# A change to a kernel

A Trainium2 kernel in Tile for eight cores. Each change is traced through the code before it is run; then its result is given, and at the end why.

## The inputs

From the reference program:

~~~python
D_MODEL = 1024
BATCH = 1
SEQ = 1024
DEPTH = 1
HEAD_DIM = 64
SWA_Q_HEADS = 8
SWA_KV_HEADS = 2
SWA_GROUP = SWA_Q_HEADS // SWA_KV_HEADS
WINDOW = 128
SWA_BLOCK = 128
DIFF_HEADS = 4
DIFF_QBLOCK = 128
ROPE_THETA = 10000.0
N_EXPERTS = 32
TOP_K = 4
D_FF = D_MODEL
SWIGLU_LIMIT = 7.0
SWIGLU_ALPHA = 1.702
MOE_BLOCK = 128
RMS_EPS = 1e-5
SWA_Q_W = SWA_Q_HEADS * HEAD_DIM
SWA_KV_W = SWA_KV_HEADS * HEAD_DIM
DIFF_QK_W = DIFF_HEADS * 2 * HEAD_DIM
DIFF_V_W = DIFF_HEADS * 2 * HEAD_DIM
IN_SPLITS = (SWA_Q_W, SWA_KV_W, SWA_KV_W, DIFF_QK_W, DIFF_QK_W, DIFF_V_W, D_MODEL, D_MODEL)
IN_WIDTH = sum(IN_SPLITS)
kernel_name = "hybrid_swa_sink_diffattn_gated_moe"
_drawn_inputs = setup_float32
def setup_float32(seed: int = 0) -> dict:
    key = jax.random.key(0)
    ks = jax.random.split(key, 22)
    n = lambda k, shape, s: jax.random.normal(k, shape, jnp.float32) * s
    L, D, E, F = DEPTH, D_MODEL, N_EXPERTS, D_FF
    return {
        "x": n(ks[0], (BATCH, SEQ, D), 1.0),
        "attn_norm_g": 1.0 + n(ks[1], (L, D), 0.01),
        "w_in": n(ks[2], (L, D, IN_WIDTH), D ** -0.5),
        "b_in": n(ks[3], (L, IN_WIDTH), 0.02),
        "swa_sinks": n(ks[4], (L, SWA_Q_HEADS), 0.5),
        "diff_lambda_q1": n(ks[5], (L, HEAD_DIM), 0.1),
        "diff_lambda_k1": n(ks[6], (L, HEAD_DIM), 0.1),
        "diff_lambda_q2": n(ks[7], (L, HEAD_DIM), 0.1),
        "diff_lambda_k2": n(ks[8], (L, HEAD_DIM), 0.1),
        "diff_subln_g": 1.0 + n(ks[9], (L, 2 * HEAD_DIM), 0.01),
        "w_swa_out": n(ks[10], (L, SWA_Q_W, D), SWA_Q_W ** -0.5),
        "w_diff_out": n(ks[11], (L, DIFF_V_W, D), DIFF_V_W ** -0.5),
        "w_o": n(ks[12], (L, D, D), D ** -0.5),
        "ffn_norm_g": 1.0 + n(ks[13], (L, D), 0.01),
        "router_w": n(ks[14], (L, D, E), D ** -0.5),
        "router_b": n(ks[15], (L, E), 0.01),
        "w1": n(ks[16], (L, E, D, 2 * F), D ** -0.5),
        "b1": n(ks[17], (L, E, 2 * F), 0.01),
        "w2": n(ks[18], (L, E, F, D), F ** -0.5),
        "b2": n(ks[19], (L, E, D), 0.01),
        "final_norm_g": 1.0 + n(ks[20], (D,), 0.01),
    }
def setup_float32(seed=0):
    import zlib
    import numpy as np
    out = dict(_drawn_inputs(seed))
    spreads = {}
    factors = {'swa_sinks': 7.391,
     'diff_lambda_q1': 29.08,
     'diff_subln_g': 7.894,
     'b1': 8.0,
     'b2': 46.537,
     'final_norm_g': 200.0,
     'ffn_norm_g': 2.922,
     'router_b': 8.872}
    for name, (base, spread) in spreads.items():
        noise = np.random.default_rng([zlib.crc32(name.encode()), seed]).standard_normal(out[name].shape)
        drawn = base * np.exp(spread * noise) if base else spread * noise
        out[name] = __import__('jax').numpy.asarray(drawn.astype(out[name].dtype))
    for name, factor in factors.items():
        out[name] = (out[name] * factor).astype(out[name].dtype)
    return out
def setup_inputs():
    return {k: jnp.asarray(v).astype(jnp.bfloat16) for k, v in setup_float32(0).items()}
~~~

## The kernel

This version passes the check below. Parts that the changes do not touch are left out, as marked.

~~~python
import math
import ml_dtypes
import numpy as np
import concourse.bass as bass
from concourse import mybir
F32 = mybir.dt.float32
BF16 = mybir.dt.bfloat16
FP16 = mybir.dt.float16
U32 = mybir.dt.uint32
I32 = mybir.dt.int32
ACT = mybir.ActivationFunctionType
ALU = mybir.AluOpType
AX = mybir.AxisListType
SEQ = 1024
D = 1024
NT = 8
EPS = 1e-5
NE = 8
NEG = -1.0e30
GROUPS = [list(range(8))]
def input_shard_spec():
    ax = ("core_a", "core_b", "hbm")
    return {
        "x": (None, ax, None),
        "w1": (None, ax[:2], None, None),
        "b1": (None, ax[:2], None),
        "w2": (None, ax[:2], ax[2], None),
    }
def _tables():
    pos = np.arange(SEQ, dtype=np.float32)
    inv = 10000.0 ** (-np.arange(0, 64, 2, dtype=np.float32) / 64)
    ang = pos[:, None] * inv[None, :].astype(np.float32)
    c, s = np.cos(ang).T, np.sin(ang).T
    c64 = np.concatenate([c, c], 0)
    s64 = np.concatenate([-s, s], 0)
    tab = np.stack([np.concatenate([c64, c64], 0), np.concatenate([s64, s64], 0)], 1)
    return tab.astype(np.float16)
def _consts():
    i = np.arange(128)
    ident = np.eye(128)
    perm = np.zeros((128, 128))
    for m in range(128):
        g, r = divmod(m, 64)
        perm[g * 64 + (r + 32) % 64, m] = 1.0
    tri = (i[:, None] < i[None, :]).astype(np.float64)
    ones = np.ones((128, 128))
    iota = np.broadcast_to(np.arange(128)[None, :], (128, 128))
    return np.concatenate([ident, perm, tri, ones, iota], 1).astype(np.float16)
def _masks():
    i = np.arange(128)
    mprev = np.where(i[None, :] > i[:, None], 0.0, NEG)
    mcur = np.where(i[None, :] <= i[:, None], 0.0, NEG)
    return np.concatenate([mprev, mcur, mcur.T, mprev.T, np.full((128, 128), NEG)], 1).astype(ml_dtypes.bfloat16)
def _f_consts():
    p = np.arange(128)[:, None]
    thr = np.broadcast_to(np.array([128.0 * j for j in range(NT)] + [1e9])[None, :], (128, NT + 1))
    tokid = np.arange(NT)[None, :] * 128 + p
    return np.concatenate([thr, tokid, p, SEQ + p, -(SEQ + p)], 1).astype(np.float32)
def kernel(tc, ins, outs):
    nc = tc.nc
# ... lines 61 to 69 left out
    hdram = nc.dram_tensor("h_all", [SEQ, D], FP16)
    ydram = nc.dram_tensor("y_part", [SEQ + 128, D], BF16)
    from contextlib import ExitStack
    with ExitStack() as stk:
# ... lines 74 to 78 left out
        def psA():
            return psp[0].tile([128, 1024], F32, name="psA", tag="A", bufs=nbuf["A"])
        def psB():
            return psp[0].tile([128, 1024], FP16, name="psB", tag="B", bufs=nbuf["B"])
        def psB32():
            return psp[0].tile([128, 512], F32, name="psB", tag="B", bufs=nbuf["B"])
        def psC(shape):
            return psp[0].tile(shape, F32, name="psC", tag="C", bufs=nbuf["C"])
        def dep(i, on):
            if on is not None:
                tc.add_manual_dep(i.ins, on.ins.name, mybir.DependencyInfo(mybir.DependencyClass.Sync, mybir.DependencyReason.DATA), reason="prefetch order")
            return i
        fstk = stk.enter_context(ExitStack())
        mp = fstk.enter_context(tc.sbuf_pool(name="mix", bufs=1, side="right"))
# ... lines 93 to 95 left out
        xl = mp.tile([128, D], BF16, name="xl")
        nc.sync.dma_start(out=xl[:], in_=x_d)
        cst = cp.tile([128, 5 * 128], FP16, name="cst")
# ... lines 99 to 102 left out
        ones = cst[:, 384:512]
        iota = cst[:, 512:640]
        gat = ap.tile([128, D], BF16, name="gat")
        nc.scalar.dma_start(out=gat[:], in_=ins["attn_norm_g"][0].partition_broadcast(128))
        def wcols(off, n):
            return w_in[:, bass.ds(off, n)].rearrange("(k p) c -> p k c", p=128)
        wq = ap.tile([128, 8, 128], BF16, name="wq")
        wkk = ap.tile([128, 8, 128], BF16, name="wkk")
        wvg = ap.tile([128, 8, 448], BF16, name="wvg")
# ... lines 112 to 115 left out
        mhalf = cp.tile([128, 8], F32, name="mhalf")
        nc.vector.memset(mhalf[:], -0.5)
        x2 = cp.tile([128, D], F32, name="x2")
        gall = cp.tile([128, NT, 32], F32, name="gall")
        pows = []
        def rstd_of(pool, ssq, n, width, name):
            v = pool.tile([128, width], F32, name=name + "v")
            nc.vector.tensor_scalar(v[:], ssq, 1.0 / n, EPS, op0=ALU.mult, op1=ALU.add)
            r = pool.tile([128, width], F32, name=name + "r")
            pows.append(nc.gpsimd.tensor_tensor(r[:], v[:], mhalf[:, 0:width], op=ALU.pow))
            return r
        sqn = wk.tile([128, D], BF16, name="sqn", tag="sqn", bufs=1)
        ssn = wk.tile([128, 1], F32, name="ssn", tag="ssn", bufs=1)
# ... lines 129 to 131 left out
        bqk = ap.tile([128, 2], BF16, name="bqk")
        bcol = b_in.rearrange("a b -> b a")
        with nc.allow_non_contiguous_dma(reason="tiny bias columns"):
            dep(nc.gpsimd.dma_start(out=bqk[0:64, 0:1], in_=bcol[bass.ds(768 + pid * 64, 64), :]), after_r1)
            dep(nc.gpsimd.dma_start(out=bqk[64:128, 0:1], in_=bcol[bass.ds(pid * 64, 64), :]), after_r1)
            dep(nc.gpsimd.dma_start(out=bqk[0:64, 1:2], in_=bcol[bass.ds(1280 + pid * 64, 64), :]), after_r1)
            dep(nc.gpsimd.dma_start(out=bqk[64:128, 1:2], in_=bcol[bass.ds(512 + (pid // 4) * 64, 64), :]), after_r1)
        bvg = ap.tile([1, 448], BF16, name="bvg")
# ... lines 140 to 143 left out
        hm = ap.tile([128, 8, 128], FP16, name="hm")
        hA = ap.tile([128, NT, 8, 128], FP16, name="hA")
        tp = psB()
        for h in range(2):
            hs = slice(h * 512, (h + 1) * 512)
            xn = wk.tile([128, 512], FP16, name="xn", tag="xn")
# ... lines 150 to 152 left out
            nc.scalar.copy(hm[:].rearrange("p k c -> p (k c)")[:, hs], tp[:, hs])
        with tc.collective(replica_groups=GROUPS, shared_outs=[hA[:]], sems=2) as cc:
            incs = []
            for h in range(2):
# ... lines 157 to 160 left out
        mark = ap.tile([128, 1], FP16, name="mark")
        after_ag = nc.vector.tensor_copy(mark[:], hA[:, 7, 7, 127:128])
        bqf = ap.tile([128, 2], F32, name="bqf")
        dep(nc.vector.tensor_scalar(bqf[:, 0:1], bqk[:, 0:1], 0.125, None, op0=ALU.mult), after_ag)
        dep(nc.vector.tensor_copy(bqf[:, 1:2], bqk[:, 1:2]), after_ag)
        tab = ap.tile([128, 2, SEQ], FP16, name="tab")
# ... lines 167 to 171 left out
        msk = ap.tile([128, 5 * 128], BF16, name="msk")
# ... lines 173 to 176 left out
        sink = ap.tile([128, 1], BF16, name="sink")
        dep(nc.gpsimd.dma_start(out=sink[:], in_=ins["swa_sinks"][0, bass.ds(pid, 1)].partition_broadcast(128)), after_ag)
        lamv = mp.tile([128, 4, 64], BF16, name="lamv")
        for i, k in enumerate(("diff_lambda_q1", "diff_lambda_q2", "diff_lambda_k1", "diff_lambda_k2")):
            dep(nc.gpsimd.dma_start(out=lamv[:, i, :], in_=ins[k][0].partition_broadcast(128)), after_ag)
        fc = cp.tile([128, 2 * NT + 4], F32, name="fc")
# ... lines 183 to 188 left out
        sinkf = ap.tile([128, 1], F32, name="sinkf")
# ... lines 190 to 193 left out
        after = [after_ag]
        def big(**kw):
            i = nc.sync.dma_start(**kw)
            dep(i, pend[-2] if len(pend) >= 2 else after[0])
            pend.append(i)
            return i
        def load_expert(pool, key, slot, row=None, ld=big):
            w1t[key] = pool.tile([128, 8, 1024], BF16, name=f"w1_{key}", tag=f"w1_{slot}")
            w2t[key] = pool.tile([128, 4, 1024], BF16, name=f"w2_{key}", tag=f"w2_{slot}")
# ... lines 203 to 213 left out
        wo = mp.tile([128, 8, D], BF16, name="wo")
        wsd = mp.tile([128, 8, D], BF16, name="wsd")
# ... lines 216 to 219 left out
        gsub = mp.tile([128, 128], BF16, name="gsub")
        dep(nc.gpsimd.dma_start(out=gsub[:], in_=ins["diff_subln_g"][0].partition_broadcast(128)), after_ag)
        gfin = cp.tile([128, D], BF16, name="gfin")
        dep(nc.gpsimd.dma_start(out=gfin[:], in_=ins["final_norm_g"][:].partition_broadcast(128)), after_ag)
        rwb = mp.tile([128, 8, 32], BF16, name="rwb")
        dep(nc.gpsimd.dma_start(out=rwb[:], in_=ins["router_w"][0].rearrange("(k p) c -> p k c", p=128)), after_ag)
        rb = mp.tile([128, 32], BF16, name="rb")
        dep(nc.gpsimd.dma_start(out=rb[:], in_=ins["router_b"][0].partition_broadcast(128)), after_ag)
        zt = ap.tile([128, 1, D], BF16, name="zt")
# ... lines 229 to 240 left out
        for i in range(2):
            pa = pas[i]
            q0 = ap.tile([128, SEQ], FP16, name=f"q0_{i}", tag="q0")
            qr = ap.tile([128, SEQ], FP16, name=f"qr_{i}")
            pr = psA()
            for h in range(2):
# ... lines 247 to 249 left out
                ta = wk.tile([128, 512], FP16, name="ta", tag="ta")
                nc.vector.tensor_tensor(ta[:], q0[:, hs], tab[:, 0, hs], op=ALU.mult)
                tb = wk.tile([128, 512], FP16, name="tb", tag="tb")
                nc.vector.tensor_tensor(tb[:], pr[:, hs], tab[:, 1, hs], op=ALU.mult)
                nc.vector.tensor_tensor(qr[:, hs], ta[:], tb[:], op=ALU.add)
            qk.append(qr)
        qT, kT = qk
        qx = ap.tile([65, SEQ], FP16, name="qx")
        kx = ap.tile([65, SEQ], FP16, name="kx")
# ... lines 259 to 261 left out
        V = ap.tile([128, NT, 194], FP16, name="V")
        nc.gpsimd.memset(V[:, :, 128:129], 1.0)
        nc.gpsimd.memset(V[:, :, 193:194], 1.0)
        sgs = ap.tile([128, NT, 256], FP16, name="sgs")
        sgr = mp.tile([128, NT, 256], FP16, name="sgr")
        lam_init = 0.8 - 0.6 * math.exp(0.0)
        nm = ap.tile([128, 16], F32, name="nm")
        def vg(t):
            pv = psC([128, 448])
            for k in range(8):
                nc.tensor.matmul(pv[:], lhsT=hA[:, t, k, :], rhs=wvg[:, k, :], start=(k == 0), stop=False)
            nc.tensor.matmul(pv[:], lhsT=ones[0:1, :], rhs=bvg[:], start=False, stop=True)
            nc.vector.tensor_copy(V[:, t, 0:128], pv[:, 0:128])
            nc.vector.tensor_copy(V[:, t, 129:193], pv[:, 128:192])
            nc.scalar.activation(sgs[:, t, :], pv[:, 192:448], ACT.Sigmoid)
        def maxima(n):
            kn = (n + 1) * 128
            S = psA()
# ... lines 280 to 297 left out
        for t in range(NT):
            if t + 1 < NT:
                maxima(t + 1)
            vg(t)
        with tc.collective(replica_groups=GROUPS, shared_outs=[sgr[:]], sems=1) as cc:
            (rs_,) = cc.sems
            inc = cc.remote_dma_broadcast_einops(sgr[:], sgs[:], remote_sem=rs_, rearrange="R P S F -> S P R F")
            cc.wait_inc(rs_, inc, acquire=[sgr[:]])
        nmb = ap.tile([128, 16], BF16, name="nmb")
        nmz = ap.tile([128, 8, 65], FP16, name="nmz")
# ... lines 308 to 310 left out
        nmr = ap.tile([1, SEQ], BF16, name="nmr")
# ... lines 312 to 321 left out
        es = ap.tile([128, 8], F32, name="es")
        nc.scalar.activation(es[:], nmb[:, 8:16], ACT.Exp, bias=sinkf[:, 0:1])
        snd = ap.tile([128, NT, 192], FP16, name="snd")
        rcv = mp.tile([128, NT, 192], FP16, name="rcv")
        one1 = ones[0:1, :]
        PT, PT2 = [], []
        for j in range(NT):
            q0_, w_ = j * 128, (NT - j) * 128
            S = psA()
# ... lines 331 to 335 left out
            P = ap.tile([128, w_], FP16, name=f"PT{j}")
# ... lines 337 to 343 left out
            P = ap.tile([128, w2_], FP16, name=f"PS{j}")
# ... lines 345 to 354 left out
            if u == 1:
                nn = slice(n - 1, n + 1)
                den = wk.tile([128, 2, 2], F32, name="den", tag="den")
                nc.vector.tensor_copy(den[:, :, 0], po[:, :, 128])
                nc.vector.tensor_tensor(den[:, :, 1], po[:, :, 193], es[:, nn], op=ALU.add)
                nc.vector.reciprocal(den[:], den[:])
                nc.vector.tensor_tensor(snd[:, nn, 0:128], po[:, :, 0:128], den[:, :, 0:1].to_broadcast([128, 2, 128]), op=ALU.mult)
                nc.vector.tensor_tensor(snd[:, nn, 128:192], po[:, :, 129:193], den[:, :, 1:2].to_broadcast([128, 2, 64]), op=ALU.mult)
        with tc.collective(replica_groups=GROUPS, shared_outs=[rcv[:]], sems=1) as cc:
            (rs_,) = cc.sems
            inc = cc.remote_dma_broadcast_einops(rcv[:], snd[:], remote_sem=rs_, rearrange="R P S F -> S P R F")
# ... lines 366 to 371 left out
        mark2 = mq.tile([128, 1], FP16, name="mark2")
        after_a2a = nc.vector.tensor_copy(mark2[:], rcv[:, 7, 191:192])
        gff = mq.tile([128, D], BF16, name="gff")
        dep(nc.gpsimd.dma_start(out=gff[:], in_=ins["ffn_norm_g"][0].partition_broadcast(128)), after_a2a)
        b1r = mq.tile([NE, 1024], BF16, name="b1r")
        for i in range(2):
            dep(nc.gpsimd.dma_start(out=b1r[:, i * 512 : (i + 1) * 512], in_=ins["b1"][0][:, bass.ds(i * 1024 + half * 512, 512)]), after_a2a)
        b2s = mq.tile([32, D], BF16, name="b2s")
        dep(nc.gpsimd.dma_start(out=b2s[:], in_=ins["b2"][0]), after_a2a)
        wp2a = stk.enter_context(tc.sbuf_pool(name="wexp3", bufs=1, reuse_waits="tile"))
        after[0] = after_a2a
# ... lines 383 to 385 left out
        lp = mq.tile([128, 2, 64], F32, name="lp")
        nc.vector.tensor_tensor(lp[:], lamv[:, 0:2, :], lamv[:, 2:4, :], op=ALU.mult)
        ls = mq.tile([128, 2], F32, name="ls")
        nc.vector.tensor_reduce(ls[:], lp[:], axis=AX.X, op=ALU.add)
        le = mq.tile([128, 2], F32, name="le")
        nc.scalar.activation(le[:], ls[:], ACT.Exp)
        nlam = mq.tile([128, 1], F32, name="nlam")
        nc.vector.tensor_tensor(nlam[:], le[:, 1:2], le[:, 0:1], op=ALU.subtract)
        nc.vector.tensor_scalar(nlam[:], nlam[:], -lam_init, None, op0=ALU.add)
        gs8 = mq.tile([128, 128], F32, name="gs8")
        nc.vector.tensor_scalar(gs8[:], gsub[:], 1.0 - lam_init, None, op0=ALU.mult)
        b1f = cp.tile([128, 8, NE], F32, name="b1f")
        b1h = mq.tile([NE, 1024], F32, name="b1h")
        nc.vector.tensor_copy(b1h[:], b1r[:])
        identf = mq.tile([NE, NE], F32, name="identf")
        nc.vector.tensor_copy(identf[:], ident[0:NE, 0:NE])
        tpb = psA()
        for j in range(8):
            nc.tensor.transpose(tpb[:, j * NE : (j + 1) * NE], b1h[:, j * 128 : (j + 1) * 128], identf[:])
        nc.vector.tensor_copy(b1f[:].rearrange("p j e -> p (j e)"), tpb[:, 0 : 8 * NE])
        nc.vector.tensor_scalar(b1f[:, 4:8, :], b1f[:, 4:8, :], 1.0, None, op0=ALU.add)
        rd = rcv[:].rearrange("p (h c) f -> p h c f", c=2)
        ob = mq.tile([128, 4, 128], F32, name="ob")
        nc.vector.scalar_tensor_tensor(ob[:], rd[:, :, 1, 0:128], nlam[:, 0:1], rd[:, :, 0, 0:128], op0=ALU.mult, op1=ALU.add)
        osw = mq.tile([128, 512], FP16, name="osw")
        nc.vector.tensor_copy(osw[:].rearrange("p (r f) -> p r f", r=8), rcv[:, :, 128:192])
        obq = mq.tile([128, 128], F32, name="obq", tag="obq", bufs=2)
        oss = mq.tile([128, 4], F32, name="oss")
        for h in range(4):
            nc.scalar.activation(obq[:], ob[:, h, :], ACT.Square, accum_out=oss[:, h : h + 1])
        orr = rstd_of(mq, oss[:], 128, 4, "on")
        obn = mq.tile([128, 4, 128], FP16, name="obn")
        for h in range(4):
            nc.vector.scalar_tensor_tensor(obn[:, h, :], ob[:, h, :], orr[:, h : h + 1], gs8[:], op0=ALU.mult, op1=ALU.mult)
        tp = psB()
        for j in range(4):
            nc.tensor.transpose(tp[:, j * 128 : (j + 1) * 128], osw[:, j * 128 : (j + 1) * 128], ident)
        oT = mq.tile([128, 1024], FP16, name="oT")
        nc.scalar.copy(oT[:, 0:512], tp[:, 0:512])
        tp = psB()
        for j in range(4):
            nc.tensor.transpose(tp[:, j * 128 : (j + 1) * 128], obn[:, j, :], ident)
        nc.scalar.copy(oT[:, 512:1024], tp[:, 0:512])
        mT = mq.tile([128, 1024], FP16, name="mT")
        for h in range(2):
            hs = slice(h * 512, (h + 1) * 512)
            rr_ = slice(4 * h, 4 * h + 4)
            pya = psA()
            for i in range(2):
                for k in range(4):
                    nc.tensor.matmul(pya[:, i * 512 : (i + 1) * 512], lhsT=oT[:, i * 512 + k * 128 : i * 512 + (k + 1) * 128], rhs=wsd[:, 4 * i + k, hs], start=(k == 0), stop=(k == 3))
            m1 = mq.tile([128, 4, 128], F32, name="m1", tag="m1", bufs=2)
            nc.vector.tensor_tensor(m1[:], pya[:, 0:512].rearrange("p (r f) -> p r f", r=4), sgr[:, rr_, 0:128], op=ALU.mult)
            m2 = mq.tile([128, 4, 128], F32, name="m2", tag="m2", bufs=2)
            nc.vector.tensor_tensor(m2[:], pya[:, 512:1024].rearrange("p (r f) -> p r f", r=4), sgr[:, rr_, 128:256], op=ALU.mult)
            mb_ = mq.tile([128, 4, 128], FP16, name="mb_", tag="mb_", bufs=2)
            nc.vector.tensor_tensor(mb_[:], m1[:], m2[:], op=ALU.add)
            tp = psB()
            for k in range(4):
                nc.tensor.transpose(tp[:, k * 128 : (k + 1) * 128], mb_[:, k, :], ident)
            nc.scalar.copy(mT[:, hs], tp[:, 0:512])
        po = psA()
        ss2 = mq.tile([128, 2], F32, name="ss2")
        sq = mq.tile([128, D], BF16, name="sq")
        for h in range(2):
            hs = slice(h * 512, (h + 1) * 512)
            for k in range(8):
                nc.tensor.matmul(po[:, hs], lhsT=mT[:, k * 128 : (k + 1) * 128], rhs=wo[:, k, hs], start=(k == 0), stop=(k == 7))
            nc.vector.tensor_tensor(x2[:, hs], po[:, hs], xl[:, hs], op=ALU.add)
            nc.scalar.activation(sq[:, hs], x2[:, hs], ACT.Square, accum_out=ss2[:, h : h + 1])
        ssx = mq.tile([128, 1], F32, name="ssx")
        nc.vector.tensor_tensor(ssx[:], ss2[:, 0:1], ss2[:, 1:2], op=ALU.add)
        r2 = rstd_of(mq, ssx[:], D, 1, "n2")
        h2b = mq.tile([128, D], FP16, name="h2b")
        h2T = mq.tile([128, D], FP16, name="h2T")
        pl = psC([128, 32])
        tp = psB()
        for h in range(2):
            hs = slice(h * 512, (h + 1) * 512)
            nc.vector.scalar_tensor_tensor(h2b[:, hs], x2[:, hs], r2[:, 0:1], gff[:, hs], op0=ALU.mult, op1=ALU.mult)
            for k in range(4 * h, 4 * h + 4):
                nc.tensor.transpose(tp[:, k * 128 : (k + 1) * 128], h2b[:, k * 128 : (k + 1) * 128], ident)
            nc.scalar.copy(h2T[:, hs], tp[:, hs])
        for k in range(8):
            nc.tensor.matmul(pl[:], lhsT=h2T[:, k * 128 : (k + 1) * 128], rhs=rwb[:, k, :], start=(k == 0), stop=(k == 7))
        lg = mq.tile([128, 32], F32, name="lg")
        nc.vector.tensor_tensor(lg[:], pl[:], rb[:], op=ALU.add)
        t8 = mq.tile([128, 8], F32, name="t8")
        nc.vector.max(t8[:], lg[:])
        nmx = mq.tile([128, 1], F32, name="nmx")
        nc.vector.tensor_scalar(nmx[:], t8[:, 0:1], -1.0, None, op0=ALU.mult)
        ex = mq.tile([128, 32], F32, name="ex")
        nc.scalar.activation(ex[:], lg[:], ACT.Exp, bias=nmx[:, 0:1])
        em = mq.tile([128, 32], F32, name="em")
        es4 = mq.tile([128, 1], F32, name="es4")
        nc.vector.scalar_tensor_tensor(em[:], lg[:], t8[:, 3:4], ex[:], op0=ALU.is_ge, op1=ALU.mult, accum_out=es4[:])
        re4 = mq.tile([128, 1], F32, name="re4")
        nc.vector.reciprocal(re4[:], es4[:])
        G = mq.tile([128, 32], F32, name="G")
        nc.vector.tensor_scalar(G[:], em[:], re4[:, 0:1], None, op0=ALU.mult)
        with tc.collective(replica_groups=GROUPS, shared_outs=[gall[:], hdram[:, :]], sems=2) as cc:
            sa, sb = cc.sems
            ib = cc.remote_dma_broadcast_einops(hdram[:, :], h2b[:], remote_sem=sb, repeat="R p f -> S (R p) f")
            ia = cc.remote_dma_broadcast_einops(gall[:], G[:], remote_sem=sa, repeat="R p f -> S p R f")
            cc.wait_inc(sa, ia, acquire=[gall[:]])
            cc.wait_inc(sb, ib, acquire=[hdram[:, :]])
        Gb = mq.tile([128, 32], FP16, name="Gb")
        nc.vector.tensor_copy(Gb[:], G[:])
        tpg = psB()
        nc.tensor.transpose(tpg[0:32, 0:128], Gb[:], ident)
        GT = mq.tile([32, 128], FP16, name="GT")
        nc.vector.tensor_copy(GT[:], tpg[0:32, 0:128])
        pb = psA()
        for h in range(2):
            nc.tensor.matmul(pb[:, h * 512 : (h + 1) * 512], lhsT=GT[:], rhs=b2s[:, h * 512 : (h + 1) * 512], start=True, stop=True)
        nc.vector.tensor_tensor(x2[:], x2[:], pb[:], op=ALU.add)
        fstk.close()
        wp2 = stk.enter_context(tc.sbuf_pool(name="wexp2", bufs=1, reuse_waits="tile"))
        mstk = stk.enter_context(ExitStack())
        dp = mstk.enter_context(tc.sbuf_pool(name="disp", bufs=1))
        mk = mstk.enter_context(tc.sbuf_pool(name="moe", bufs=2))
        pstk.close()
        psp[0] = pstk.enter_context(tc.psum_pool(name="psm", bufs=2))
        nbuf.update(A=1, C=4)
        g4 = dp.tile([128, NE, NT], F32, name="g4")
        nc.vector.tensor_copy(g4[:], gall[:, :, bass.ds((pid // 2) * NE, NE)].rearrange("p t e -> p e t"))
        mb = dp.tile([128, NE, NT], FP16, name="mb")
        nc.vector.tensor_scalar(mb[:], g4[:], 0.0, None, op0=ALU.is_gt)
        pp = psC([128, NE, NT])
        nc.tensor.matmul(pp[:], lhsT=tri, rhs=mb[:], start=True, stop=False)
        for kt in range(NT - 1):
            n = NT - 1 - kt
            nc.tensor.matmul(pp[:, :, kt + 1 :], lhsT=ones, rhs=mb[:, :, kt : kt + 1].to_broadcast([128, NE, n]), start=False, stop=(kt == NT - 2))
        pc = psC([128, NE])
        for kt in range(NT):
            nc.tensor.matmul(pc[:], lhsT=ones, rhs=mb[:, :, kt], start=(kt == 0), stop=(kt == NT - 1))
        cnt = dp.tile([128, NE], F32, name="cnt")
        posm = dp.tile([128, NE, NT], F32, name="posm")
        ge = dp.tile([128, NE, NT, NT + 1], F32, name="ge")
        bsum = dp.tile([128, NE, NT], F32, name="bsum")
        rr = dp.tile([128, NE, NT], F32, name="rr")
        boh = dp.tile([128, NE, NT, NT], F32, name="boh")
        bv2 = dp.tile([128, NE, NT, NT, 2], FP16, name="bv2")
        idxf = dp.tile([128, NE, NT], F32, name="idxf")
        idxd = dp.tile([128, NE, NT], F32, name="idxd")
        gate = dp.tile([128, NE, NT], F32, name="gate")
        idxg = dp.tile([128, NE, 2], U32, name="idxg")
        idxs = dp.tile([128, NE, 2], U32, name="idxs")
        val = dp.tile([128, NE, NT], F32, name="val")
        rb_ = dp.tile([128, NT], F32, name="rb_")
        def prep(e0, e1):
            ne = e1 - e0
            es = slice(e0, e1)
            nk = ne * NT
            def fl(t):
                return t[:, es].rearrange("p e t -> p (e t)")
            nc.vector.scalar_tensor_tensor(posm[:, es], pp[:, es], 1.0, mb[:, es], op0=ALU.add, op1=ALU.mult)
            nc.vector.tensor_scalar(posm[:, es], posm[:, es], -1.0, None, op0=ALU.add)
            gev = ge[:, es].rearrange("p e t b -> p (e t) b")
            nc.vector.tensor_tensor(gev, fl(posm).unsqueeze(2).to_broadcast([128, nk, NT + 1]), thr.unsqueeze(1).to_broadcast([128, nk, NT + 1]), op=ALU.is_ge)
            nc.vector.tensor_reduce(fl(bsum), gev[:, :, 1:NT], axis=AX.X, op=ALU.add)
            nc.vector.scalar_tensor_tensor(fl(rr), fl(bsum), -128.0, fl(posm), op0=ALU.mult, op1=ALU.add)
            bo = boh[:, es].rearrange("p e t b -> p (e t) b")
            nc.vector.tensor_tensor(bo, gev[:, :, 0:NT], gev[:, :, 1 : NT + 1], op=ALU.subtract)
            for e in range(e0, e1):
                nc.vector.tensor_tensor(bv2[:, e, :, :, 0], boh[:, e], tokid.unsqueeze(2).to_broadcast([128, NT, NT]), op=ALU.mult)
            nc.vector.tensor_tensor(bv2[:, es].rearrange("p e t b v -> p (e t) b v")[:, :, :, 1], bo, fl(g4).unsqueeze(2).to_broadcast([128, nk, NT]), op=ALU.mult)
        def index(e, eng):
            roh = mk.tile([128, NT, 128], FP16, name="roh", tag="roh")
            for kt in range(NT):
                eng.tensor_scalar(roh[:, kt, :], iota, rr[:, e, kt : kt + 1], None, op0=ALU.is_equal)
            pi = psC([128, NT, 2])
            for kt in range(NT):
                nc.tensor.matmul(pi[:], lhsT=roh[:, kt, :], rhs=bv2[:, e, kt], start=(kt == 0), stop=(kt == NT - 1))
            nc.vector.tensor_copy(idxg[:, e, :], pi[:, 0:2, 0])
            nc.vector.tensor_copy(idxf[:, e, :], pi[:, :, 0])
            nc.vector.tensor_tensor(idxd[:, e, :], pi[:, :, 0], val[:, e, :], op=ALU.add)
            nc.vector.tensor_copy(idxs[:, e, :], idxd[:, e, 0:2])
            nc.vector.tensor_copy(gate[:, e, :], pi[:, :, 1])
        last_g = [None]
        def gather(ix, tag="xg", bufs=2):
            xgt = mk.tile([128, D], FP16, name="xgt", tag=tag, bufs=bufs)
            last_g[0] = nc.gpsimd.indirect_dma_start(
                out=xgt[:], out_offset=None, in_=hdram[:, :],
                in_offset=bass.IndirectOffsetOnAxis(ap=ix, axis=0),
            )
            return xgt
        def up(xgt, tag, bufs=2):
            xT = mk.tile([128, 8, 128], FP16, name="xT", tag=tag, bufs=bufs)
            tp = psB()
            for k in range(8):
                nc.tensor.transpose(tp[:, k * 128 : (k + 1) * 128], xgt[:, k * 128 : (k + 1) * 128], ident)
            nc.scalar.copy(xT[:].rearrange("p k c -> p (k c)"), tp[:])
            return xT
        def first(key, b1v, xT):
            aT = mk.tile([128, 4, 128], FP16, name="aT", tag="aT")
            for j in range(4):
                pg = psC([128, 2, 128])
                for i in range(2):
                    for k in range(8):
                        nc.tensor.matmul(pg[:, i, :], lhsT=w1t[key][:, k, i * 512 + j * 128 : i * 512 + (j + 1) * 128], rhs=xT[:, k, :], start=(k == 0), stop=(k == 7))
                gc = mk.tile([128, 128], F32, name="gc", tag="gc")
                nc.vector.tensor_scalar(gc[:], pg[:, 0, :], b1v(j), 7.0, op0=ALU.add, op1=ALU.min)
                sgm = mk.tile([128, 128], F32, name="sgm", tag="sgm")
                nc.scalar.activation(sgm[:], gc[:], ACT.Sigmoid, scale=1.702)
                ud = mk.tile([128, 128], F32, name="ud", tag="ud")
                nc.vector.tensor_scalar(ud[:], pg[:, 1, :], b1v(4 + j), 8.0, op0=ALU.add, op1=ALU.min)
                tt = mk.tile([128, 128], F32, name="tt", tag="tt")
                nc.vector.scalar_tensor_tensor(tt[:], ud[:], -6.0, gc[:], op0=ALU.max, op1=ALU.mult)
                nc.vector.tensor_tensor(aT[:, j, :], tt[:], sgm[:], op=ALU.mult)
            return aT
        def second(key, aT, gcol, icol):
            py = psA()
            for k in range(4):
                for h in range(2):
                    nc.tensor.matmul(py[:, h * 512 : (h + 1) * 512], lhsT=aT[:, k, :], rhs=w2t[key][:, k, h * 512 : (h + 1) * 512], start=(k == 0), stop=(k == 3))
            ys = mk.tile([128, D], BF16, name="ys", tag="ys")
            nc.scalar.mul(ys[:, 0:512], py[:, 0:512], gcol)
            nc.vector.tensor_scalar(ys[:, 512:1024], py[:, 512:1024], gcol, None, op0=ALU.mult)
            nc.gpsimd.indirect_dma_start(
                out=ydram[:, :],
                out_offset=bass.IndirectOffsetOnAxis(ap=icol, axis=0),
                in_=ys[:],
                in_offset=None,
                compute_op=ALU.add,
            )
        xg = {}
        def pre(e, b):
            xg[e, b] = gather(idxg[:, e, b : b + 1], f"xg{b}")
            return last_g[0]
        with tc.manual_schedule(engines={mybir.EngineType.PE}):
            prep(0, 1)
            nc.vector.tensor_copy(cnt[:], pc[:])
            nc.vector.tensor_scalar(rb_[:], thr[:, 0:NT], prow[:, 0:1], None, op0=ALU.add)
            nc.vector.tensor_tensor(val[:], cnt[:].unsqueeze(2).to_broadcast([128, NE, NT]), rb_[:].unsqueeze(1).to_broadcast([128, NE, NT]), op=ALU.is_gt)
            nc.vector.tensor_scalar(val[:], val[:], ndum[:, 0:1], dum[:, 0:1], op0=ALU.mult, op1=ALU.add)
            index(0, nc.vector)
            pre(0, 0)
            pre(0, 1)
            prep(1, 2)
            index(1, nc.vector)
            pre(1, 0)
            after[0] = pre(1, 1)
            pend.clear()
            for e in range(4, 6):
                load_expert(wp2, e, e)
            jb = dp.tile([128, NE, NT], F32, name="jb")
            nc.vector.tensor_tensor(jb[:], cnt[:].unsqueeze(2).to_broadcast([128, NE, NT]), thr[:, 0:NT].unsqueeze(1).to_broadcast([128, NE, NT]), op=ALU.is_gt)
            nbi = dp.tile([128, NE], I32, name="nbi")
            nc.vector.tensor_copy(nbi[:], jb[:, :, 1])
            two = [nc.values_load(nbi[0:1, e : e + 1], min_val=0, max_val=1) for e in range(NE)]
            xT0 = up(xg[0, 0], "xT0")
            NB2 = NT - 2
            NJ = NE * NB2
            ordm = dp.tile([128, NJ], F32, name="ordm")
            eov = dp.tile([128, NE, NB2], F32, name="eov")
            nc.vector.tensor_copy(eov[:], iota[:, 0:NE].unsqueeze(2).to_broadcast([128, NE, NB2]))
            act = dp.tile([128, NJ], F32, name="act")
            nc.vector.tensor_copy(act[:].rearrange("p (e b) -> p e b", e=NE), jb[:, :, 2:NT])
            novi = dp.tile([128, 1], I32, name="novi")
            def order():
                cur = act
                sft = 1
                while sft < NJ:
                    nx = dp.tile([128, NJ], F32, name=f"cum{sft}")
                    nc.vector.tensor_copy(nx[:, 0:sft], cur[:, 0:sft])
                    nc.vector.tensor_tensor(nx[:, sft:], cur[:, sft:], cur[:, 0 : NJ - sft], op=ALU.add)
                    cur = nx
                    sft *= 2
                nc.vector.tensor_tensor(ordm[:], cur[:], act[:], op=ALU.mult)
                nc.vector.tensor_scalar(ordm[:], ordm[:], -1.0, None, op0=ALU.add)
                nc.vector.tensor_copy(novi[:], cur[:, NJ - 1 : NJ])
            om = ordm[:].rearrange("p (e b) -> p e b", e=NE)
            def item_e(o, tag):
                t = dp.tile([128, 4], F32, name=f"it{tag}", tag=f"it{tag}")
                junk = dp.tile([128, NE, NB2], F32, name=f"jk{tag}", tag="jk")
                nc.vector.scalar_tensor_tensor(junk[:], om, o, eov[:], op0=ALU.is_equal, op1=ALU.mult, accum_out=t[:, 0:1])
                u = dp.tile([128, 3], U32, name=f"iu{tag}", tag=f"iu{tag}")
                nc.vector.tensor_copy(u[:, 0:1], t[:, 0:1])
                er = nc.values_load(u[0:1, 0:1].bitcast(I32), engines=(mybir.EngineType.SP,), min_val=0, max_val=NE - 1)
                return t, u, er
            def item(o, tag, t, u):
                for i, tab in enumerate((idxf[:, :, 2:NT], idxd[:, :, 2:NT], gate[:, :, 2:NT])):
                    junk = dp.tile([128, NE, NB2], F32, name=f"jk{tag}", tag="jk")
                    nc.vector.scalar_tensor_tensor(junk[:], om, o, tab, op0=ALU.is_equal, op1=ALU.mult, accum_out=t[:, i + 1 : i + 2])
                nc.vector.tensor_copy(u[:, 1:3], t[:, 1:3])
                sel = dp.tile([128, NE], F32, name=f"is{tag}", tag="is")
                nc.vector.tensor_scalar(sel[:], eov[:, :, 0], t[:, 0:1], None, op0=ALU.is_equal)
                bm = dp.tile([128, 8, NE], F32, name=f"ib{tag}", tag="ib")
                nc.vector.tensor_tensor(bm[:], b1f[:], sel[:].unsqueeze(1).to_broadcast([128, 8, NE]), op=ALU.mult)
                bo = dp.tile([128, 8], F32, name=f"io{tag}", tag=f"io{tag}")
                nc.vector.tensor_reduce(bo[:], bm[:], axis=AX.X, op=ALU.add)
                return bo
            NO = 4
            def slot_pool(sl):
                return wp if sl < 3 else (wp2a if sl == 3 else wp2)
            xo, its = {}, {}
            for e in range(NE):
                if e == 0:
                    order()
                if e == 1:
                    ites = [item_e(float(o), str(o)) for o in range(NO)]
                if e == 6:
                    for o in range(NO):
                        t, u, er = ites[o]
                        its[o] = t, u, item(float(o), str(o), t, u)
                aT = first(e, lambda j: b1f[:, j, e : e + 1], xT0)
                xT1 = up(xg[e, 1], "xT1")
                if e + 2 < NE:
                    prep(e + 2, e + 3)
                    index(e + 2, nc.vector)
                if e + 1 < NE:
                    xT0 = up(xg[e + 1, 0], "xT0")
                if e + 2 < NE:
                    pre(e + 2, 0)
                    pre(e + 2, 1)
                if e >= NE - 2:
                    o = e - NE + 2
                    xo[o] = gather(its[o][1][:, 1:2], f"xg{o % 2}")
                second(e, aT, gate[:, e, 0:1], idxs[:, e, 0:1])
                with tc.If(two[e] > 0):
                    aT = first(e, lambda j: b1f[:, j, e : e + 1], xT1)
                    second(e, aT, gate[:, e, 1:2], idxs[:, e, 1:2])
                if e < 2:
                    load_expert(wp, 6 + e, e)
                elif e < 2 + NO:
                    load_expert(slot_pool(e), f"o{e - 2}", e, row=ites[e - 2][2])
            xTo = up(xo[0], "xT0")
            nov = nc.values_load(novi[0:1, 0:1], min_val=0, max_val=NJ)
            def over(o, xT):
                key = f"o{o}"
                t, u, bo = its[o]
                if o + 2 < NO:
                    xo[o + 2] = gather(its[o + 2][1][:, 1:2], f"xg{o % 2}")
                aT = first(key, lambda j: bo[:, j : j + 1], xT)
                xn_ = up(xo[o + 1], f"xT{(o + 1) % 2}") if o + 1 < NO else None
                second(key, aT, t[:, 3:4], u[:, 2:3])
                with tc.If(nov > o + 1):
                    if o + 1 < NO:
                        over(o + 1, xn_)
                    else:
                        ctr = dp.tile([128, 1], F32, name="ctr")
                        nc.vector.memset(ctr[:], float(NO))
                        with tc.For_i(NO, nov, 1) as i:
                            t, u, er = item_e(ctr[:, 0:1], "l")
                            bo = item(ctr[:, 0:1], "l", t, u)
                            nc.vector.tensor_scalar(ctr[:], ctr[:], 1.0, None, op0=ALU.add)
                            load_expert(wp, "ol", 0, row=er, ld=nc.sync.dma_start)
                            aT = first("ol", lambda j: bo[:, j : j + 1], up(gather(u[:, 1:2], "roh"), "xTl", 1))
                            second("ol", aT, t[:, 3:4], u[:, 2:3])
            with tc.If(nov > 0):
                over(0, xTo)
        mstk.close()
        ep = stk.enter_context(tc.sbuf_pool(name="fin", bufs=1))
        identb = ep.tile([128, 128], BF16, name="identb")
        nc.vector.tensor_copy(identb[:], ident)
        yr = [ep.tile([128, NT, 512], BF16, name=f"yr{h}") for h in range(2)]
        with tc.collective(replica_groups=GROUPS, shared_outs=[yr[0][:], yr[1][:]], shared_ins=[ydram[0:SEQ, :]], sems=2) as cc:
            incs = []
            for h in range(2):
                incs.append(cc.remote_dma_broadcast_einops(yr[h][:], ydram[0:SEQ, h * 512 : (h + 1) * 512], remote_sem=cc.sems[h], rearrange="R (S p) f -> S p R f"))
            cc.wait_inc(cc.sems[0], incs[0], acquire=[yr[0][:]])
            cc.wait_inc(cc.sems[1], incs[1], acquire=[yr[1][:]], acquire_for_writing=[ydram[0:SEQ, :]])
        sq = ep.tile([128, D], BF16, name="sqf")
        ss3 = ep.tile([128, 2], F32, name="ss3")
        py = psA()
        for h in range(2):
            hs = slice(h * 512, (h + 1) * 512)
            for r in range(NT):
                nc.tensor.matmul(py[:, hs], lhsT=identb[:], rhs=yr[h][:, r, :], start=(r == 0), stop=(r == NT - 1))
            nc.vector.tensor_tensor(x2[:, hs], x2[:, hs], py[:, hs], op=ALU.add)
            nc.scalar.activation(sq[:, hs], x2[:, hs], ACT.Square, accum_out=ss3[:, h : h + 1])
        ssy = ep.tile([128, 1], F32, name="ssy")
        nc.vector.tensor_tensor(ssy[:], ss3[:, 0:1], ss3[:, 1:2], op=ALU.add)
        r3 = rstd_of(ep, ssy[:], D, 1, "n3")
        fo = [ep.tile([128, 512], BF16, name=f"fo{h}") for h in range(2)]
        fall = [ep.tile([128, NT, 512], BF16, name=f"fall{h}") for h in range(2)]
        for h in range(2):
            hs = slice(h * 512, (h + 1) * 512)
            nc.vector.scalar_tensor_tensor(fo[h][:], x2[:, hs], r3[:, 0:1], gfin[:, hs], op0=ALU.mult, op1=ALU.mult)
        with tc.collective(replica_groups=GROUPS, shared_outs=[fall[0][:], fall[1][:]], sems=2) as cc:
            incs = [cc.remote_dma_broadcast_einops(fall[h][:], fo[h][:], remote_sem=cc.sems[h], repeat="R p f -> S p R f") for h in range(2)]
            for h in range(2):
                cc.wait_inc(cc.sems[h], incs[h], acquire=[fall[h][:]])
        for h in range(2):
            nc.sync.dma_start(out=out[0].rearrange("(r p) f -> p r f", p=128)[:, :, h * 512 : (h + 1) * 512], in_=fall[h][:])
~~~

## The check

Each version is built for the chip and then run in the instruction-level simulator with its race detector on. The run must end, and the outputs must be finite and agree with the reference within bounds. A version can fail by a data race, a semaphore race, a deadlock, NaN or inf, wrong values, a read of memory that it has not written, or a refusal by the build. The simulator fills memory that was never written with NaN and refuses most reads of bytes that still belong to an earlier tile. Tile gives a tile its slot at its first write; tiles of one tag take their slots in the order in which the code first writes them, while other ready work may be reordered; a deadlock over slots is found when the kernel is built. The race detector takes semaphore waits and drains, with what follows from them, as order. Queue order serves between TensorE's matmuls and transposes, except in the row-tile case below; on another engine it does not order a compute instruction's write after an earlier compute instruction's read, whatever the distance. It also counts as data races, when nothing orders them, two engines on one PSUM bank and 32-partition quadrant, reads included; two matmuls from different row tiles of one tiling mode into one bank and quadrant; and two Pool instructions in which different Q7 cores both read or both write the same 16 partitions, the cores being counted from each operand's start partition. A wait on an engine's compute instruction covers its earlier compute instructions. Most reads of SBUF or PSUM bytes last written under another tensor's name are refused, padding included.

## Change 1, to the kernel above

~~~diff
--- before.py
+++ after.py
@@ -550,10 +550,13 @@
             for e in range(e0, e1):
                 nc.vector.tensor_tensor(bv2[:, e, :, :, 0], boh[:, e], tokid.unsqueeze(2).to_broadcast([128, NT, NT]), op=ALU.mult)
             nc.vector.tensor_tensor(bv2[:, es].rearrange("p e t b v -> p (e t) b v")[:, :, :, 1], bo, fl(g4).unsqueeze(2).to_broadcast([128, nk, NT]), op=ALU.mult)
-        def index(e, eng):
+        def onehot(e):
+            prep(e, e + 1)
             roh = mk.tile([128, NT, 128], FP16, name="roh", tag="roh")
             for kt in range(NT):
-                eng.tensor_scalar(roh[:, kt, :], iota, rr[:, e, kt : kt + 1], None, op0=ALU.is_equal)
+                nc.vector.tensor_scalar(roh[:, kt, :], iota, rr[:, e, kt : kt + 1], None, op0=ALU.is_equal)
+            return roh
+        def index(e, roh):
             pi = psC([128, NT, 2])
             for kt in range(NT):
                 nc.tensor.matmul(pi[:], lhsT=roh[:, kt, :], rhs=bv2[:, e, kt], start=(kt == 0), stop=(kt == NT - 1))
@@ -613,17 +616,17 @@
         def pre(e, b):
             xg[e, b] = gather(idxg[:, e, b : b + 1], f"xg{b}")
             return last_g[0]
-        with tc.manual_schedule(engines={mybir.EngineType.PE}):
-            prep(0, 1)
+        with tc.manual_schedule(engines={mybir.EngineType.PE, mybir.EngineType.DVE, mybir.EngineType.Activation, mybir.EngineType.Pool}):
+            ro = {0: onehot(0)}
             nc.vector.tensor_copy(cnt[:], pc[:])
             nc.vector.tensor_scalar(rb_[:], thr[:, 0:NT], prow[:, 0:1], None, op0=ALU.add)
             nc.vector.tensor_tensor(val[:], cnt[:].unsqueeze(2).to_broadcast([128, NE, NT]), rb_[:].unsqueeze(1).to_broadcast([128, NE, NT]), op=ALU.is_gt)
             nc.vector.tensor_scalar(val[:], val[:], ndum[:, 0:1], dum[:, 0:1], op0=ALU.mult, op1=ALU.add)
-            index(0, nc.vector)
+            index(0, ro[0])
             pre(0, 0)
             pre(0, 1)
-            prep(1, 2)
-            index(1, nc.vector)
+            ro[1] = onehot(1)
+            index(1, ro[1])
             pre(1, 0)
             after[0] = pre(1, 1)
             pend.clear()
@@ -635,6 +638,7 @@
             nc.vector.tensor_copy(nbi[:], jb[:, :, 1])
             two = [nc.values_load(nbi[0:1, e : e + 1], min_val=0, max_val=1) for e in range(NE)]
             xT0 = up(xg[0, 0], "xT0")
+            ro[2] = onehot(2)
             NB2 = NT - 2
             NJ = NE * NB2
             ordm = dp.tile([128, NJ], F32, name="ordm")
@@ -681,10 +685,6 @@
                 return wp if sl < 3 else (wp2a if sl == 3 else wp2)
             xo, its = {}, {}
             for e in range(NE):
-                if e == 0:
-                    order()
-                if e == 1:
-                    ites = [item_e(float(o), str(o)) for o in range(NO)]
                 if e == 6:
                     for o in range(NO):
                         t, u, er = ites[o]
@@ -692,17 +692,21 @@
                 aT = first(e, lambda j: b1f[:, j, e : e + 1], xT0)
                 xT1 = up(xg[e, 1], "xT1")
                 if e + 2 < NE:
-                    prep(e + 2, e + 3)
-                    index(e + 2, nc.vector)
+                    index(e + 2, ro[e + 2])
+                    pre(e + 2, 0)
+                    pre(e + 2, 1)
                 if e + 1 < NE:
                     xT0 = up(xg[e + 1, 0], "xT0")
-                if e + 2 < NE:
-                    pre(e + 2, 0)
-                    pre(e + 2, 1)
                 if e >= NE - 2:
                     o = e - NE + 2
                     xo[o] = gather(its[o][1][:, 1:2], f"xg{o % 2}")
                 second(e, aT, gate[:, e, 0:1], idxs[:, e, 0:1])
+                if e == 0:
+                    order()
+                if e == 1:
+                    ites = [item_e(float(o), str(o)) for o in range(NO)]
+                if e + 3 < NE:
+                    ro[e + 3] = onehot(e + 3)
                 with tc.If(two[e] > 0):
                     aT = first(e, lambda j: b1f[:, j, e : e + 1], xT1)
                     second(e, aT, gate[:, e, 1:2], idxs[:, e, 1:2])
~~~

### Trace

1. The diff, hunk by hunk.
 - Hunk 1: `index(e, eng)` splits. `onehot(e)` calls `prep(e, e + 1)` and writes `roh` (pool `mk`, tag "roh", 2 slots). `index(e, roh)` keeps the `pi` matmuls (tag C) and the DVE copies.
 - Hunk 2: the manual schedule also takes DVE, Activation and Pool. The head calls `onehot` then `index` for experts 0 and 1.
 - Hunk 3: `ro[2] = onehot(2)` follows `up(xg[0, 0], "xT0")`.
 - Hunk 4: `order()` and the `item_e` list leave the head of the trip.
 - Hunk 5: `index(e + 2, ro[e + 2])` and both `pre` calls precede `up(xg[e + 1, 0])`. After `second`, in order: `order()` at e=0, `item_e` at e=1, `onehot(e + 3)`.

2. Is every expert prepared and indexed once? `onehot` runs for 0, 1 and 2 before the loop. Trips e=0..4 call it for 3..7, and e=5 gives 8, which fails `e + 3 < NE`. `index` runs for 0 and 1 before the loop and for 2..7 in trips 0..5. Trip 0 uses `ro[2]`, trip 1 uses `ro[3]` from trip 0, and trip 5 uses `ro[7]` from trip 4. No key is missing. Within each `onehot`, `prep` writes `rr[:, e]` and `bv2[:, e]` before `roh` reads `rr` and the matmul reads `bv2`.

3. Does the head still write before it reads? `onehot(0)` needs `pp`, `mb`, `g4`, `thr` and `tokid`; it uses neither `cnt` nor `val`. Those follow: `cnt` from `pc`, then `rb_`, then `val`, which `index(0, ro[0])` reads in its `idxd` add. Every read follows its writer on the now fixed DVE order, and Tile supplies the waits.

4. "roh" has two slots. Can an in-order DVE stall on one whose release lies behind itself? First writes go ro[0], ro[1], ro[2] and so on. `ro[2]` takes the slot of `ro[0]`, last read by the eight PE matmuls of `index(0)`, already ahead in PE order. In trip 0, `ro[3]` takes the slot of `ro[1]`, read by `index(1)`. In trip 4, `ro[7]` takes that of `ro[5]`, read by `index(5)` in trip 3. Each release depends only on earlier PE work. The later `gather(u[:, 1:2], "roh")` has the same 2048 bytes per partition and comes after `index(7)`.

5. Does moving the gathers ahead of `up(xg[e + 1, 0])` demand a third slot? Tag xg0 has two. In trip e, `pre(e + 2, 0)` takes the slot of `xg[e, 0]`, read by `up` in trip e-1 (or before the loop for e=0). `xg[e + 1, 0]` holds the other. `pre(e + 2, 1)` takes the slot of `xg[e, 1]`, whose reader `xT1 = up(xg[e, 1], "xT1")` stands just above. At e=6, `xo[0]` in xg0 replaces `xg[6, 0]`, read in trip 5; at e=7, `xo[1]` in xg1 replaces `xg[6, 1]`, read in trip 6. Two slots are enough.

6. PSUM: tag C has 4 slots. `pp` stays live until the last `prep`, now in trip 4 instead of trip 5; `pc` leaves after `cnt`. That leaves three slots for `pg` and `pi`. PE asks in order: four `pg` of `first`, then `pi`. The fourth `pg` waits on DVE reads of the first, which precede everything else of the trip on DVE. `pi` is evacuated by the copies in `index`, before `second` on DVE. `psA` has one slot: `second` fills it, and its ACT half and DVE half evacuate separate 512-column banks. No wait points forward.

7. A cycle among four fixed queues is the main question. Take trip 0.
 - PE: `first(0)`, xT1 transposes, `pi` for 2, xT0 transposes, `second(0)`, the If.
 - DVE: four rounds of gc, ud, tt, aT; the five `index(2)` writes; the ys half; `order`; `onehot(3)`; the If.
 - ACT: four sigmoids, xT1 copy, xT0 copy, ys half.
 - Pool: gathers for (2,0) and (2,1), then the scatter.

 In a round, aT waits on the ACT sigmoid, which waits on gc, earlier on DVE; gc waits on a PE product. The xT0 copy needs gather (1,0), issued before the loop. The gathers need `idxg[:, 2]`, written by DVE before ys. The scatter needs both ys halves. Every edge points to earlier code, and a set of queues all in code order has no cycle when every edge points backward.

8. SP is not in the manual set. Can it close a cycle? `item_e` loads `er` on SP from `u`, written by DVE at e=1 after `second(1)`. The first user is `load_expert` in trip 2, after `ites` exists. If SP took the `er` load early, it would block until DVE reaches trip 1's tail, which needs experts 0 and 1 only; experts 4 and 5 are wanted from trip 4. The body of `load_expert` is partly left out, so its weight DMAs are judged only by their visible placement, which is unchanged. `two` is loaded before `up(xg[0, 0])`, from `nbi`, which DVE writes earlier.

9. Do moved reads still see finished data? `order()` reads `act`, filled from `jb` before the loop, and writes `ordm` and `novi`. `item_e` at e=1 reads `ordm` one trip later. `item` at e=6 reads `idxf[:, :, 2:NT]`, `idxd` and `gate` for all experts; `index(7)` ran in trip 5. `novi` is loaded after the loop. The move shortens nothing below its need.

10. Tiles crossing the If: `ro[e + 3]` is written before `with tc.If(two[e] > 0)` and read after it. The block allocates aT, gc, sgm, ud, tt, ys, `pg` and `py`, never "roh", so the slot is intact whichever branch runs. The tile is written unconditionally.

11. Races and operands. Pool carries only gathers and scatters here, so two Pool compute instructions never meet. Queue order alone would not make a DVE read after write safe, as the Trainium skill's VectorE page warns, since the DRAIN is no visibility fence; but Tile tracks each tile's accesses and emits semaphores, and a manual order changes order, not dependencies. `onehot` uses the same `tensor_scalar` with an fp32 [128,1] scalar as before, now always on `nc.vector`, which every earlier call passed too. SBUF tiles keep their shapes and counts.

12. The tail: in `over`, `gather(xo[o + 2])` reuses the slot of `xg[7, o]`, read by an earlier `up`. In the For_i body, `item_e`, `item`, the increment of `ctr`, then `up(gather(...))`, `first` and `second` are already in dependency order, so fixing four queues adds no forward wait.

13. Weighing. No fault was found. The riskiest new access is the write of `ro[e + 3]` into the slot of `ro[e + 1]` ahead of the If on a fixed DVE queue; it is closed by `index(e + 1, ro[e + 1])` having its PE reads a trip earlier, in `index(e + 2, ro[e + 2])` of trip e-1. What remains is a deadlock through the hidden lines of `load_expert` or the builder's handling of manual queues around If and For_i. The forecast is a pass.

Verdict before the run: it passes the check (chance of passing: 86 in 100).

### Result

The version deadlocked.

~~~text
concourse.bass_interp.DeadlockException: Deadlock detected!
Tile psC_1461 (needed by I-1459, BassTileConditionalBlock from kernel.py::710) is waiting for a slot of tag 'C' of pool 'psm' (bufs=4); only 1 of that tag's slots is held (by psC_975), but this control-flow block can't start until as many are free as its body uses.
Tile w1_6_1580 (needed by I-1582, InstDMACopy from kernel.py::196) is waiting for a slot of tag 'w1_0' of pool 'wexp' (bufs=1); all of that tag's slots are held by w1_0_218.
If the tiles on a line above must be live at the same time, raise bufs= for their tag or give some of them another tag.
Core 0, ins I-1583, InstDMACopy from kernel.py::196 deadlocked waiting for instruction I-1582, InstDMACopy from kernel.py::196 to start in instruction I-1583
Core 0, ins I-1584, InstDMACopy from kernel.py::196 deadlocked waiting for instruction I-1582, InstDMACopy from kernel.py::196 to complete in instruction I-1584
Core 0, ins I-1590, InstMatmult from kernel.py::589 deadlocked waiting for instruction I-1459, BassTileConditionalBlock from kernel.py::710 to start in instruction I-1590
Core 0, ins I-1590, InstMatmult from kernel.py::589 deadlocked waiting for instruction I-1540, InstMatmult from kernel.py::589 to start in instruction I-1590
Core 0, ins I-1591, InstMatmult from kernel.py::589 deadlocked waiting for instruction I-1540, InstMatm
~~~

## Trying a fix

The first line says that the block of `with tc.If(two[e] > 0)` needs free slots of tag C for `psC_1461`, and that only `psC_975` holds one. Its body calls `first`, whose four `pg` tiles use all 4 slots. The only C tile read after the first If is `pp`: `pc` ends at `cnt`, each `pi` inside `index`. `prep` reads `pp` per expert. Before, only PE was fixed, so those DVE reads could move ahead of the If; putting DVE in `manual_schedule` leaves `onehot(4)` to `onehot(7)` behind it. The `w1_6_1580` wait likely follows, since the blocked body still reads expert 0's weights. The message is cut in its I-1590 line. `pp` must be released before the loop: filling all of `posm` once does so without another tile and keeps the fixed queues.

~~~diff
--- before.py
+++ after.py
@@ -534,4 +534,6 @@
         val = dp.tile([128, NE, NT], F32, name="val")
         rb_ = dp.tile([128, NT], F32, name="rb_")
+        nc.vector.scalar_tensor_tensor(posm[:], pp[:], 1.0, mb[:], op0=ALU.add, op1=ALU.mult)
+        nc.vector.tensor_scalar(posm[:], posm[:], -1.0, None, op0=ALU.add)
         def prep(e0, e1):
             ne = e1 - e0
@@ -540,6 +542,4 @@
             def fl(t):
                 return t[:, es].rearrange("p e t -> p (e t)")
-            nc.vector.scalar_tensor_tensor(posm[:, es], pp[:, es], 1.0, mb[:, es], op0=ALU.add, op1=ALU.mult)
-            nc.vector.tensor_scalar(posm[:, es], posm[:, es], -1.0, None, op0=ALU.add)
             gev = ge[:, es].rearrange("p e t b -> p (e t) b")
             nc.vector.tensor_tensor(gev, fl(posm).unsqueeze(2).to_broadcast([128, nk, NT + 1]), thr.unsqueeze(1).to_broadcast([128, nk, NT + 1]), op=ALU.is_ge)
~~~

The last read of `pp` now precedes the loop, so each If can find four free C slots once `pg` and `pi` are evacuated. `posm` keeps its size and values, and later `prep` calls only read slices of it. No tile is added to SBUF or PSUM. The other tags of the body, aT, gc, sgm, ud, tt, ys and A, have no tile live across the If. A second deadlock in the hidden lines of `load_expert` or in the overflow blocks is the remaining risk; a pass is likelier. Chance of passing: 83 in 100.

The patched version passed the check.

The run confirms that freeing `pp` before the loop clears both waits; the patched version was not run on a chip. The patch cures the fault for the check and gives up only the per-expert split of the `posm` writes. "The only C tile read after the first If" holds for tiles made before it: later `pg` and `pi` are read after it too. The `w1_6_1580` reading rests on printed lines: in trip 0 `load_expert(wp, 6 + e, e)` asks for tag `w1_0` after an If whose body reads `w1t[0]`. The message is cut in its I-1591 line, not in an I-1590 line.

## Why change 1 failed

The rule that decides the case comes from the message: this control-flow block can't start until as many slots of tag C are free as its body uses. Slots that rotate one by one outside a block must be free together before it, as many as its body uses. Before change 1, DVE was outside `tc.manual_schedule`, so the scheduler could place every `prep` ahead of the first If; that freedom, likely, and no line of the code, released `pp` in time.

On a chip. The build stops while the instructions are being ordered, so no program exists and nothing reaches a chip.

The trace in hindsight. Step 6 went wrong. It wrote "`pp` stays live until the last `prep`, now in trip 4" and "That leaves three slots for `pg` and `pi`", then closed with "No wait points forward". It assumed that three slots suffice because `pg` tiles can rotate. That holds for `first` outside a block, but the If is scheduled as one unit.

Step 7 repeated the error: "Every edge points to earlier code" covers one trip and leaves out the release of `pp`, whose last reader `onehot(7)` stands after four Ifs. Step 10 checked the If for "roh" and listed `pg` among its tiles, but did not count four `pg` against three free slots.

The counts were on the page: `for j in range(4)` with one `psC` each, `C=4`, and `pp[:, es]` read inside `prep`. Steps 8 and 12 looked for cycles elsewhere, so neither met this one.

To carry over. When a change fixes an engine's order around If blocks, take the slots of each tag that the If body's own tiles use, add the tiles made outside that are still live there, and compare with `bufs`. A tile whose last reader now stands behind the block on that engine keeps its slot throughout.
